# A change to a kernel

A Trainium2 kernel in Tile. Each change is traced through the code before it is run; then its result is given, and at the end why.

## The inputs

From the reference program:

~~~python
D_MODEL = 1024
BATCH = 1
SEQ = 512
DEPTH = 2
POOL_WIDTH = D_MODEL // 4
POOL_WINDOWS = (2, 4, 8, 16)
POOL_GROUPS = len(POOL_WINDOWS)
POOL_GROUP_DIM = POOL_WIDTH // POOL_GROUPS
CONV_WIDTH = D_MODEL // 4
CONV_K = 3
HEAD_DIM = 64
ATTN_HEADS = 8
ATTN_WIDTH = ATTN_HEADS * HEAD_DIM
ROPE_DIM = HEAD_DIM // 4
ROPE_THETA = 500000.0
MOBA_BLOCK = 256
MOBA_TOPK = 3
Q_CHUNK = 32
N_BRANCH = 3
IN_WIDTH = POOL_WIDTH + 3 * CONV_WIDTH + 3 * ATTN_WIDTH + N_BRANCH * D_MODEL
D_FF = -(-8 * D_MODEL // (3 * 256)) * 256
EPS = 1e-6
NEG = -1e30
POS_OFFSET_MAX = 1024
kernel_name = "hybrid_pool_conv_moba_adaln_block"
_drawn_inputs = setup_inputs
def setup_inputs(seed: int = 0) -> dict:
    key = jax.random.key(seed)
    ks = jax.random.split(key, 24)
    L = DEPTH
    def nrm(k, shape, fan_in, gain=1.0):
        return gain * fan_in ** -0.5 * jax.random.normal(k, shape, jnp.float32)
    def gain_init(k, shape):
        return 1.0 + 0.1 * jax.random.normal(k, shape, jnp.float32)
    x = jax.random.normal(ks[0], (BATCH, SEQ, D_MODEL), jnp.float32)
    c = jax.random.normal(ks[1], (BATCH, D_MODEL), jnp.float32)
    positions = (jnp.arange(SEQ, dtype=jnp.int32)[None, :]
                 + jax.random.randint(ks[2], (BATCH, 1), 0, POS_OFFSET_MAX, dtype=jnp.int32))
    return {
        "x": x,
        "c": c,
        "positions": positions,
        "norm1_w": gain_init(ks[3], (L, D_MODEL)),
        "norm2_w": gain_init(ks[4], (L, D_MODEL)),
        "w_ada": nrm(ks[5], (L, D_MODEL, 6 * D_MODEL), D_MODEL, 0.5),
        "b_ada": 0.02 * jax.random.normal(ks[6], (L, 6 * D_MODEL), jnp.float32),
        "w_in": nrm(ks[7], (L, D_MODEL, IN_WIDTH), D_MODEL),
        "pool_w": nrm(ks[8], (L, POOL_GROUPS, POOL_GROUP_DIM, POOL_GROUP_DIM), POOL_GROUP_DIM),
        "pool_scale": gain_init(ks[9], (L, POOL_WIDTH)),
        "conv_w": nrm(ks[10], (L, CONV_K, CONV_WIDTH), CONV_K),
        "q_norm_w": gain_init(ks[11], (L, HEAD_DIM)),
        "k_norm_w": gain_init(ks[12], (L, HEAD_DIM)),
        "p_pool": nrm(ks[13], (L, POOL_WIDTH, D_MODEL), POOL_WIDTH),
        "p_conv": nrm(ks[14], (L, CONV_WIDTH, D_MODEL), CONV_WIDTH),
        "p_attn": nrm(ks[15], (L, ATTN_WIDTH, D_MODEL), ATTN_WIDTH),
        "w_out": nrm(ks[16], (L, D_MODEL, D_MODEL), D_MODEL),
        "w_gate": nrm(ks[17], (L, D_MODEL, D_FF), D_MODEL),
        "w_up": nrm(ks[18], (L, D_MODEL, D_FF), D_MODEL),
        "w_down": nrm(ks[19], (L, D_FF, D_MODEL), D_FF),
    }
def setup_inputs(seed=0):
    import zlib
    import numpy as np
    out = dict(_drawn_inputs(seed))
    spreads = {}
    factors = {'q_norm_w': 8.0, 'k_norm_w': 8.0}
    for name, (base, spread) in spreads.items():
        noise = np.random.default_rng([zlib.crc32(name.encode()), seed]).standard_normal(out[name].shape)
        drawn = base * np.exp(spread * noise) if base else spread * noise
        out[name] = __import__('jax').numpy.asarray(drawn.astype(out[name].dtype))
    for name, factor in factors.items():
        out[name] = (out[name] * factor).astype(out[name].dtype)
    return out
~~~

## The kernel

This version passes the check below. Parts that the changes do not touch are left out, as marked.

~~~python
import math
from collections import deque
from contextlib import ExitStack
import numpy as np
import concourse.bass as bass
import concourse.tile as tile
from concourse import mybir
from concourse._compat import with_exitstack
from concourse.masks import make_identity
F32 = mybir.dt.float32
F32R = mybir.dt.float32r
I32 = mybir.dt.int32
AF = mybir.ActivationFunctionType
ALU = mybir.AluOpType
AX = mybir.AxisListType
PSUM = bass.MemoryType.PSUM
P = 128
D = 1024
S = 512
L = 2
KT = D // P
HEADS = 8
HD = 64
PAIRS = HEADS // 2
TT = S // P
ROPE = HD // 4
HALF = ROPE // 2
THETA = 500000.0
WINDOWS = (2, 4, 8, 16)
NWIN = max(WINDOWS)
BLOCK = 256
DFF = 2816
NF = DFF // P
FH = NF // 2
EPS = 1e-6
NEG = -1e30
SCALE = 1.0 / math.sqrt(HD)
C_BLOCKS = 8
FA = 3
C_N1, C_N2, C_ADA, C_PS, C_CW = 0, 8, 16, 64, 66
C_QK = 72
NCOL = 74
SH1, SC1, G1, SH2, SC2, G2 = range(6)
TWO_PI = 2.0 * math.pi
# ... lines 45 to 47 left out
ROUND = 1.5 * 2.0**23
PI_SAFE = 3.1415925
GATE2 = ([("gate", j) for j in range(6)] + [("attn", 0), ("attn", 1), ("gate", 6), ("gate", 7)]
         + [("attn", j) for j in range(2, 8)])
@with_exitstack
def hybrid_trunk(ctx, tc, xT, ws, ada0, ada, cols, pool_w, qk_w, cT, pos, con, out):
    nc = tc.nc
    V, A, T = nc.vector, nc.scalar, nc.tensor
    const = ctx.enter_context(tc.tile_pool(name="const", bufs=1))
    big = ctx.enter_context(tc.tile_pool(name="big", bufs=46))
    wp = ctx.enter_context(tc.tile_pool(name="wp", bufs=4))
    work = ctx.enter_context(tc.tile_pool(name="work", bufs=2))
    small = ctx.enter_context(tc.tile_pool(name="small", bufs=4))
    psum = ctx.enter_context(tc.tile_pool(name="psum", bufs=4, space=PSUM))
    uid = [0]
    def nm(s):
        uid[0] += 1
        return f"{s}{uid[0]}"
    def bigt(dt=F32R):
        return big.tile([P, S], dt, tag="big", name=nm("big"))
    def tmp():
        return work.tile([P, S], F32, tag="tmp", name=nm("tmp"), bufs=5)
    def ps_mm():
        return psum.tile([P, S], F32, tag="mm", name=nm("mm"), bufs=4)
    def ps_pair():
        return psum.tile([P, 2, S], F32, tag="pair", name=nm("pair"), bufs=2)
    def w4(shape, dt=F32):
        return work.tile(shape, dt, tag="w4", name=nm("w4"), bufs=6)
    def sm(shape, dt=F32, tag="sm", bufs=8):
        return small.tile(shape, dt, tag=tag, name=nm(tag), bufs=bufs)
    f32 = lambda ap: ap.bitcast(F32)
    TICK = 4 * S
    clock = [0, 0]
    fibers = []
    bulk = deque()
    bulk_rate, credit = [0.0], [0.0]
    def run_bulk(amount):
        credit[0] = min(credit[0] + amount, 4.0)
        while bulk and credit[0] >= 0:
            cost, fn = bulk.popleft()
            credit[0] -= cost
            fn()
    def flush_bulk():
        while bulk:
            bulk.popleft()[1]()
    def tick():
        for f in list(fibers):
            f[0] -= 1
            if f[0] <= 0:
                n = next(f[1], None)
                if n is None:
                    fibers.remove(f)
                else:
                    f[0] = n
        run_bulk(bulk_rate[0])
    def drain():
        while fibers:
            tick()
    def matmul(*a, **k):
        tc.keep_in_program_order(T.matmul(*a, **k))
    def transpose(*a):
        tc.keep_in_program_order(T.transpose(*a))
    def mm3(o, lhs, rhs, start, stop, main=True):
        matmul(o, lhs[0], rhs[0], start=start, stop=False)
        matmul(o, lhs[0], rhs[1], start=False, stop=False)
        matmul(o, lhs[1], rhs[0], start=False, stop=stop)
        if main:
            clock[0] += o.shape[-1]
            if clock[0] >= TICK:
                clock[0] -= TICK
                tick()
    def cut(pair, *ix):
        return pair[0][ix], pair[1][ix]
    x = [const.tile([P, S], F32, name=f"x{k}") for k in range(KT)]
    colt = const.tile([P, L, NCOL], F32, name="colt")
    cact = const.tile([P, KT], F32, name="cact")
    cont = const.tile([P, con.shape[1]], F32, name="cont")
    qkw = const.tile([P, L, 2, ROPE], F32, name="qkw")
    post = const.tile([P, TT], I32, name="post")
    A.dma_start(cact, cT)
    A.dma_start(colt, cols)
    INV, M4, M16 = cont[:, 0:2], cont[:, 2:3], cont[:, 3:4]
    INVC = [cont[:, 4:4 + NWIN], cont[:, 4 + NWIN:4 + 2 * NWIN]]
    FREQ = cont[:, 4 + 2 * NWIN:4 + 2 * NWIN + HALF]
    ident = const.tile([P, P], F32, name="ident")
    make_identity(nc, ident)
    ones = const.tile([P, P], F32, name="ones")
    nc.gpsimd.memset(ones, 1.0)
    mask = const.tile([P, P], F32, name="mask")
    nc.gpsimd.memset(mask, 0.0)
    nc.gpsimd.affine_select(out=mask, in_=mask, compare_op=ALU.is_ge, fill=NEG,
                            base=0, pattern=[[-1, P]], channel_multiplier=1)
    epst = const.tile([P, 1], F32, name="epst")
    nc.gpsimd.memset(epst, EPS)
    csil = const.tile([P, KT], F32, name="csil")
    A.activation(csil, cact, AF.Silu)
    chunks = deque()
    for l in range(L):
        off = 0
        for blocks in _plan():
            chunks.append((l, off, len(blocks)))
            off += len(blocks) * P * P
    loaded = deque()
    def load_w():
        l, off, n = chunks.popleft()
        raw = wp.tile([P, C_BLOCKS, P], F32, tag="raw", name=nm("raw"), bufs=3)
        nc.sync.dma_start(raw[:, :n], ws[l, off:off + n * P * P].rearrange("(p b n) -> p b n", p=P, n=P))
        hi = wp.tile([P, C_BLOCKS, P], F32R, tag="whi", name=nm("whi"), bufs=4)
        A.activation(hi[:, :n], raw[:, :n], AF.Copy)
        lo = wp.tile([P, C_BLOCKS, P], F32R, tag="wlo", name=nm("wlo"), bufs=4)
        V.tensor_sub(lo[:, :n], raw[:, :n], f32(hi)[:, :n])
        return hi, lo
    def next_w(ahead=3):
        while chunks and len(loaded) <= ahead:
            loaded.append(load_w())
        return loaded.popleft()
    def wblk(w, b):
        return w[0][:, b, :], w[1][:, b, :]
    def wrow(w, b0):
        return (w[0][:, b0:b0 + 4, :].rearrange("p b n -> p (b n)"),
                w[1][:, b0:b0 + 4, :].rearrange("p b n -> p (b n)"))
    mod = [const.tile([P, 6, KT], F32, name=f"mod{l}") for l in range(L)]
    amod = [[const.tile([P, KT], F32, name=f"am{l}{i}") for i in range(2)] for l in range(L)]
    def fold_scale(l, i, j0, j1):
        part = SC1 if i == 0 else SC2
        nw = colt[:, l, (C_N1 if i == 0 else C_N2) + j0:(C_N1 if i == 0 else C_N2) + j1]
        V.scalar_tensor_tensor(amod[l][i][:, j0:j1], mod[l][:, part, j0:j1], 1.0, nw,
                               op0=ALU.add, op1=ALU.mult)
    def ada_first(j):
        acc = tmp()[:, :2 * P]
        for half in range(2):
            aw = w4([P, KT // 2, 2 * P])
            nc.sync.dma_start(aw, ada0[j, :, half * KT * P:(half + 1) * KT * P]
                              .rearrange("p (k n) -> p k n", n=2 * P))
            for kk in range(KT // 2):
                k = half * KT // 2 + kk
                if k == 0:
                    V.tensor_scalar(acc, aw[:, 0, :], csil[:, 0:1], None, op0=ALU.mult)
                else:
                    V.scalar_tensor_tensor(acc, aw[:, kk, :], csil[:, k:k + 1], acc,
                                           op0=ALU.mult, op1=ALU.add)
        return acc
    def ada_first_cols(j, acc, bank):
        for b in range(2):
            o = bank[:, 2 * j + b:2 * j + b + 1]
            matmul(o, acc[:, b * P:(b + 1) * P], ones[:, 0:1], start=True, stop=True)
            A.activation(mod[0][:, SH1 + b, j:j + 1], o, AF.Identity,
                         bias=colt[:, 0, C_ADA + b * KT + j:C_ADA + b * KT + j + 1])
        nw = colt[:, 0, C_N1 + j:C_N1 + j + 1]
        A.activation(amod[0][0][:, j:j + 1], mod[0][:, SC1, j:j + 1], AF.Identity, scale=nw, bias=nw)
    ada_state = {}
    def ada_step(l, part, k):
        aw = wp.tile([P, D], F32, tag="raw", name=nm("raw"), bufs=3)
        A.dma_start(aw, ada[l, k * P:(k + 1) * P, part * D:(part + 1) * D])
        if k == 0:
            ada_state[l, part] = work.tile([P, KT, P], F32, tag="acc", name=nm("acc"), bufs=1)
        acc = ada_state[l, part].rearrange("p k n -> p (k n)")
        if k == 0:
            V.tensor_scalar(acc, aw, csil[:, 0:1], None, op0=ALU.mult)
        else:
            V.scalar_tensor_tensor(acc, aw, csil[:, k:k + 1], acc, op0=ALU.mult, op1=ALU.add)
    def ada_cols(l, part, half):
        pt = ps_mm().rearrange("p (b n) -> p b n", n=P)
        for b in range(4):
            transpose(pt[:, b, :], ada_state[l, part][:, 4 * half + b, :], ident)
        red = sm([P, 4], tag="mred")
        V.tensor_reduce(red, pt, axis=AX.X, op=ALU.add)
        o = 4 * half
        V.tensor_add(mod[l][:, part, o:o + 4], red, colt[:, l, C_ADA + part * KT + o:C_ADA + part * KT + o + 4])
        if part in (SC1, SC2):
            fold_scale(l, 0 if part == SC1 else 1, o, o + 4)
    def ada_cols_later(l, part):
        for half in range(2):
            ada_cols(l, part, half)
            yield 1
    def ada_tasks(l, parts):
        out = []
        for part in parts:
            for k in range(KT):
                out.append((1.2, lambda part=part, k=k: ada_step(l, part, k)))
            out.append((0.2, lambda part=part: fibers.append([2, ada_cols_later(l, part)])))
        return out
    def table(func, after):
        A.activation(sm([P, 1], tag="tab", bufs=1), after, func)
    cosc = const.tile([P, TT, ROPE], F32, name="cosc")
    sins = const.tile([P, TT, ROPE], F32, name="sins")
    def rotary():
        posf = const.tile([P, TT], F32, name="posf")
        V.tensor_copy(posf, post)
        ang = const.tile([P, TT, HALF], F32, name="ang")
        V.tensor_mul(ang, posf.unsqueeze(2).to_broadcast([P, TT, HALF]),
                     FREQ.unsqueeze(1).to_broadcast([P, TT, HALF]))
        for which in range(2):
            y = sm([P, TT, HALF], tag="rope", bufs=4)
            V.tensor_scalar(y, ang, 1.0 / TWO_PI, 0.25 * which, op0=ALU.mult, op1=ALU.add)
            V.tensor_scalar(y, y, ROUND, ROUND, op0=ALU.add, op1=ALU.subtract)
            r = sm([P, TT, HALF], tag="rope", bufs=4)
            V.scalar_tensor_tensor(r, y, -RED1, ang, op0=ALU.mult, op1=ALU.add)
            V.scalar_tensor_tensor(r, y, -RED2, r, op0=ALU.mult, op1=ALU.add)
            V.scalar_tensor_tensor(r, y, -RED3, r, op0=ALU.mult, op1=ALU.add)
            V.tensor_scalar(r, r, 0.5 * math.pi * which, PI_SAFE, op0=ALU.add, op1=ALU.min)
            V.tensor_scalar(r, r, -PI_SAFE, None, op0=ALU.max)
            dst = (sins, cosc)[which]
            A.activation(dst[:, :, :HALF], r, AF.Sin)
            V.tensor_copy(dst[:, :, HALF:], dst[:, :, :HALF])
    class Norm:
        def __init__(self):
            self.acc = bigt(F32)
            self.last = bigt(F32)
            self.rstd = bigt(F32)
            self.hi = [bigt() for _ in range(KT)]
            self.lo = [bigt() for _ in range(KT)]
        def add(self, k, lo, hi):
            if k == 0:
                A.activation(self.acc[:, lo:hi], x[k][:, lo:hi], AF.Square)
            elif k < KT - 1:
                sq = tmp()
                A.activation(sq[:, lo:hi], x[k][:, lo:hi], AF.Square)
                V.tensor_add(self.acc[:, lo:hi], self.acc[:, lo:hi], sq[:, lo:hi])
            else:
                V.tensor_mul(self.last[:, lo:hi], x[k][:, lo:hi], x[k][:, lo:hi])
        def stat(self, lo, hi, bank):
            matmul(bank[:, lo:hi], ones, self.acc[:, lo:hi], start=True, stop=False)
            matmul(bank[:, lo:hi], ones, self.last[:, lo:hi], start=False, stop=True)
            self.newton(lo, hi, bank)
        def newton(self, lo, hi, bank):
            n = hi - lo
            ss = bank[:, lo:hi]
            y, v, t = tmp(), tmp(), tmp()
            A.activation(y[:, :n], ss, AF.Abs_reciprocal_sqrt, bias=epst, scale=1.0 / D)
            V.tensor_scalar(v[:, :n], ss, 1.0 / D, EPS, op0=ALU.mult, op1=ALU.add)
            V.tensor_mul(t[:, :n], v[:, :n], y[:, :n])
            V.scalar_tensor_tensor(t[:, :n], t[:, :n], -0.5, y[:, :n], op0=ALU.mult, op1=ALU.mult)
            V.scalar_tensor_tensor(self.rstd[:, lo:hi], t[:, :n], 1.5, y[:, :n],
                                   op0=ALU.add, op1=ALU.mult)
            self.y = y
        def apply(self, l, i, k, lo, hi):
            a = amod[l][i][:, k:k + 1]
            sh = mod[l][:, SH1 if i == 0 else SH2, k:k + 1]
            t = tmp()
            V.scalar_tensor_tensor(t[:, lo:hi], x[k][:, lo:hi], a, self.rstd[:, lo:hi],
                                   op0=ALU.mult, op1=ALU.mult)
            A.activation(self.hi[k][:, lo:hi], t[:, lo:hi], AF.Identity, bias=sh)
            V.scalar_tensor_tensor(self.lo[k][:, lo:hi], t[:, lo:hi], sh,
                                   f32(self.hi[k])[:, lo:hi], op0=ALU.add, op1=ALU.subtract)
        def apply_first(self, k):
            xn, t = bigt(F32), tmp()
            nc.gpsimd.tensor_mul(xn, x[k], self.rstd)
            a, sh = amod[0][0][:, k:k + 1], mod[0][:, SH1, k:k + 1]
            A.activation(self.hi[k], xn, AF.Identity, scale=a, bias=sh)
            A.activation(t, xn, AF.Identity, scale=a, bias=sh)
            V.tensor_sub(self.lo[k], t, f32(self.hi[k]))
        def k(self, k):
            return self.hi[k], self.lo[k]
    def split_from(src, scale=None):
        hi, lo = bigt(), bigt()
        if scale is None:
            A.activation(hi, src, AF.Copy)
            V.tensor_sub(lo, src, f32(hi))
        else:
            A.activation(hi, src, AF.Copy, scale=scale)
            V.scalar_tensor_tensor(lo, src, scale, f32(hi), op0=ALU.mult, op1=ALU.subtract)
        return hi, lo
    HALVES = [(k, h * BLOCK, (h + 1) * BLOCK) for h in range(2) for k in range(2)]
    REST = [(k, 0, S) for k in range(2, KT)]
    def rsqrt_small(ss, shape, n):
        v, y, t = sm(shape, tag="rq", bufs=3), sm(shape, tag="rq", bufs=3), sm(shape, tag="rq", bufs=3)
        V.tensor_scalar(v, ss, 1.0 / n, EPS, op0=ALU.mult, op1=ALU.add)
        yi = y.bitcast(I32)
        V.tensor_scalar(yi, v.bitcast(I32), 1, None, op0=ALU.arith_shift_right)
        V.tensor_scalar(yi, yi, -1.0, float(0x5F3759DF), op0=ALU.mult, op1=ALU.add)
        for _ in range(4):
            V.tensor_mul(t, v, y)
            V.scalar_tensor_tensor(t, t, -0.5, y, op0=ALU.mult, op1=ALU.mult)
            V.scalar_tensor_tensor(y, t, 1.5, y, op0=ALU.add, op1=ALU.mult)
        return y
    def qk_evac(which, qk, ss, t, src):
        A.activation(qk[t][:, which], src.rearrange("p (h d) -> p h d", d=HD), AF.Copy)
        sq = tmp()
        A.activation(sq, src, AF.Square)
        V.tensor_reduce(ss[:, t, which, :], sq.rearrange("p (h d) -> p h d", d=HD), axis=AX.X, op=ALU.add)
    def rope_tables(l):
        wc, wsn = sm([P, TT, 2, ROPE], tag="rtab", bufs=2), sm([P, TT, 2, ROPE], tag="rtab", bufs=2)
        for o, src in ((wc, cosc), (wsn, sins)):
            V.tensor_mul(o, src.unsqueeze(2).to_broadcast([P, TT, 2, ROPE]),
                         qkw[:, l].unsqueeze(1).to_broadcast([P, TT, 2, ROPE]))
        return wc, wsn
    def rope(qk, t, wc, wsn):
        shape = [P, 2, HEADS, ROPE]
        r = tmp()
        rot = r[:, :2 * P].rearrange("p (w h d) -> p w h d", h=HEADS, d=ROPE)
        crs = r[:, 2 * P:].rearrange("p (w h d) -> p w h d", h=HEADS, d=ROPE)
        q = qk[t][:, :, :, 0:ROPE]
        V.tensor_mul(rot, q, wc[:, t].unsqueeze(2).to_broadcast(shape))
        V.tensor_mul(crs, q, wsn[:, t].unsqueeze(2).to_broadcast(shape))
        V.tensor_sub(q[:, :, :, 0:HALF], rot[:, :, :, 0:HALF], crs[:, :, :, HALF:ROPE])
        V.tensor_add(q[:, :, :, HALF:ROPE], rot[:, :, :, HALF:ROPE], crs[:, :, :, 0:HALF])
    def to_features(l, qk, which, hp):
        pt = ps_mm()
        for t in range(TT):
            transpose(pt[:, t * P:(t + 1) * P],
                      qk[t][:, which, 2 * hp:2 * hp + 2, :].rearrange("p h d -> p (h d)"), ident)
        return split_from(pt, scale=colt[:, l, C_QK + which:C_QK + which + 1])
    GAP = (2, 3, 3, 3)
    WAIT = (2, 3, 3, 3)
    def unit(hp, i, q, k, v, y, nrq, prq):
# ... lines 354 to 393 left out
        ph, pl = w4([P, i + 1, 2, P], F32R), w4([P, i + 1, 2, P], F32R)
        for aa in ([0, 1],) if i < 2 else ([0], [1]):
            tp = ps_mm().rearrange("p (j a q) -> p j a q", a=len(aa), q=P)[:, :i + 1]
            for a in aa:
                for j in range(i + 1):
                    transpose(tp[:, j, a - aa[0], :], pr[a][:, j * P:(j + 1) * P], ident)
            dst = (slice(None), slice(None), slice(aa[0], aa[-1] + 1))
            A.activation(ph[dst], tp, AF.Copy)
            V.tensor_sub(pl[dst], tp, f32(ph)[dst])
        yield 2
        po = ps_mm()
        for j in range(i + 1):
            mm3(po[:, :2 * P], cut(v[hp], slice(None), j),
                (ph[:, j].rearrange("p a q -> p (a q)"), pl[:, j].rearrange("p a q -> p (a q)")),
                j == 0, j == i, main=False)
        c = slice(i * P, (i + 1) * P)
        for a in range(2):
            r = slice(a * HD, (a + 1) * HD)
            A.activation(y[0][r, c], po[r, a * P:(a + 1) * P], AF.Copy)
            V.tensor_sub(y[1][r, c], po[r, a * P:(a + 1) * P], f32(y[0])[r, c])
    def start(gen):
        n = next(gen, None)
        if n is not None:
            fibers.append([n, gen])
    def attention(l, qk, v, nrq, prq, y_attn):
        for hp in range(PAIRS):
            q, k = to_features(l, qk, 0, hp), to_features(l, qk, 1, hp)
            y = bigt(), bigt()
            y_attn.append(y)
            yield 2
            for i in range(TT):
                start(unit(hp, i, q, k, v, y, nrq, prq))
                if i < TT - 1:
                    yield GAP[i]
            yield 1
    scratch = ps_pair()
    norm = Norm()
    table(AF.Abs_reciprocal_sqrt, csil[:, 0:1])
    for k in range(KT):
        nc.sync.dma_start(x[k], xT[k * P:(k + 1) * P, :])
        sq = tmp()
        A.activation(sq, x[k], AF.Square)
        if k % 2 == 0:
            even = sq
        else:
            V.tensor_add(sq, even, sq)
            matmul(scratch[:, 0], ones, sq, start=(k == 1), stop=(k == KT - 1))
    norm.newton(0, S, scratch[:, 0])
    acc = [ada_first(0), ada_first(1)]
    ada_first_cols(0, acc[0], scratch[:, 1])
    norm.apply_first(0)
    for t, src in ((cont, con), (qkw, qk_w), (post, pos)):
        A.dma_start(t, src)
    for l in range(L):
        col = lambda c, n=1: colt[:, l, c:c + n]
        pair_a, pair_b = ps_pair(), scratch
        q_ps = [pair_a[:, 0], pair_a[:, 1], pair_b[:, 0], ps_mm()]
        f_ps = [ps_mm(), ps_mm(), ps_mm()]
        held = {}
        for n, (k, lo, hi) in enumerate([(k, 0, S) for k in range(KT)] if l == 0 else HALVES + REST):
            if k not in held:
                held[k] = next_w()
            if l == 0:
                if k + 2 < KT:
                    acc.append(ada_first(k + 2))
                if k + 1 < KT:
                    ada_first_cols(k + 1, acc[k + 1], scratch[:, 1])
                    norm.apply_first(k + 1)
            elif n == 2:
                norm.stat(BLOCK, S, bank)
                for kk, l2, h2 in HALVES[2:] + REST:
                    norm.apply(l, 0, kk, l2, h2)
            w = held[k]
            h = norm.k(k)
            for t in range(lo // P, hi // P):
                mm3(q_ps[t], cut(h, slice(None), slice(t * P, (t + 1) * P)), wrow(w, 0), k == 0, k == KT - 1)
            for z in range(3):
                mm3(f_ps[z][:, lo:hi], wblk(w, 4 + z), cut(h, slice(None), slice(lo, hi)),
                    k == 0 and lo == 0, k == KT - 1)
        del held
        if l == 0:
            rotary()
        qk = [w4([P, 2, HEADS, HD]) for _ in range(TT)]
        ss = sm([P, TT, 2, HEADS], tag="ssq", bufs=1)
        for t in range(TT):
            qk_evac(0, qk, ss, t, q_ps[t])
        def feature_tile(o, w):
            for k in range(KT):
                mm3(o, wblk(w, k), norm.k(k), k == 0, k == KT - 1)
        def wide():
            pr = ps_pair()
            groups = [pr[:, 0], pr[:, 1], ps_mm(), ps_mm()]
            for c in range(4):
                w = next_w()
                for kk in range(2):
                    k = 2 * c + kk
                    for t in range(TT):
                        mm3(groups[t], cut(norm.k(k), slice(None), slice(t * P, (t + 1) * P)),
                            wrow(w, 4 * kk), k == 0, k == KT - 1)
            return groups
        def winbuf():
            return work.tile([P, NWIN + S], F32, tag="win", name=nm("win"), bufs=3)
        pw = {}
        def pool_weights():
            pwr = work.tile([P, 2, P], F32, tag="pwr", name=nm("pwr"), bufs=1)
            nc.gpsimd.memset(pwr, 0.0)
            for g in range(4):
                r = slice((g % 2) * HD, (g % 2 + 1) * HD)
                A.dma_start(pwr[r, g // 2, r], pool_w[l, g])
            pw["h"] = work.tile([P, 2, P], F32R, tag="pwh", name=nm("pwh"), bufs=1)
            pw["l"] = work.tile([P, 2, P], F32R, tag="pwl", name=nm("pwl"), bufs=1)
            A.activation(pw["h"], pwr, AF.Copy)
            V.tensor_sub(pw["l"], pwr, f32(pw["h"]))
        pooled = {}
        def pool_chain(j, src):
            u = winbuf()
            nc.gpsimd.memset(u[:, :NWIN], 0.0)
            A.activation(u[:, NWIN:], src, AF.Copy)
            cur = [u]
            sides = []
            def step(shift):
                if len(sides) < 2:
                    b_ = winbuf()
                    nc.gpsimd.memset(b_[:, :NWIN], 0.0)
                    sides.append(b_)
                else:
                    b_ = sides[0] if cur[0] is sides[1] else sides[1]
                a_ = cur[0]
                lo = NWIN - shift
                if (j, shift) in ((0, 2), (1, 8)):
                    V.scalar_tensor_tensor(b_[:, NWIN:], a_[:, lo:lo + S], M4 if j == 0 else M16,
                                           a_[:, NWIN:], op0=ALU.mult, op1=ALU.add)
                else:
                    V.tensor_add(b_[:, NWIN:], a_[:, lo:lo + S], a_[:, NWIN:])
                cur[0] = b_
            def finish():
                s_ = cur[0][:, NWIN:]
                po = tmp()
                V.scalar_tensor_tensor(po[:, NWIN:], s_[:, NWIN:], INV[:, j:j + 1], u[:, 2 * NWIN:],
                                       op0=ALU.mult, op1=ALU.subtract)
                V.tensor_mul(po[:, :NWIN], s_[:, :NWIN], INVC[j])
                V.tensor_sub(po[:, :NWIN], po[:, :NWIN], u[:, NWIN:2 * NWIN])
                pooled[j] = split_from(po)
            for shift in ((1, 2) if j == 0 else (1, 2, 4, 8)):
                bulk.append((0.6, lambda shift=shift: step(shift)))
            bulk.append((1.5, finish))
        cv = {}
        def conv_chain(j, z):
            def go():
                c = bigt(F32)
                cv[j] = c
                A.activation(c, z[:, NWIN:], AF.Copy, scale=col(C_CW + 2 * 2 + j))
                V.scalar_tensor_tensor(c, z[:, NWIN - 1:NWIN - 1 + S], col(C_CW + 2 + j), c,
                                       op0=ALU.mult, op1=ALU.add)
                V.scalar_tensor_tensor(c, z[:, NWIN - 2:NWIN - 2 + S], col(C_CW + j), c,
                                       op0=ALU.mult, op1=ALU.add)
            bulk.append((1.3, go))
        bulk_rate[0] = 1.4
        pool_chain(0, f_ps[0])
        uc = [bigt(F32), None]
        A.activation(uc[0], f_ps[2], AF.Copy)
        bulk.append((0.4, pool_weights))
        pool1 = bigt(F32)
        A.activation(pool1, f_ps[1], AF.Copy)
        for j in range(2):
            if j == 1:
                pu = ps_mm()
                feature_tile(pu, next_w())
                uc[1] = bigt(F32)
                A.activation(uc[1], pu, AF.Copy)
            pc = ps_mm()
            feature_tile(pc, next_w())
            flush_bulk()
            z = winbuf()
            nc.gpsimd.memset(z[:, NWIN - 2:NWIN], 0.0)
            V.tensor_mul(z[:, NWIN:], pc, uc[j])
            conv_chain(j, z)
            if j == 1:
                bulk.append((0, lambda: pool_chain(1, pool1)))
        k_ps = wide()
        for t in range(TT):
            qk_evac(1, qk, ss, t, k_ps[t])
        flush_bulk()
        y_pool, y_conv = [], []
        wc, wsn = rope_tables(l)
        rs = []
        nrq, prq = sm([P, TT, HEADS], tag="nrq", bufs=2), sm([P, TT, HEADS], tag="nrq", bufs=2)
        def rstds():
            y = rsqrt_small(ss, [P, TT, 2, HEADS], HD)
            rs.append(y)
            V.tensor_scalar(nrq, y[:, :, 0], -SCALE, None, op0=ALU.mult)
            V.tensor_scalar(prq, y[:, :, 0], SCALE, None, op0=ALU.mult)
        def scale_k(t):
            V.tensor_mul(qk[t][:, 1], qk[t][:, 1], rs[0][:, t, 1].unsqueeze(2).to_broadcast([P, HEADS, HD]))
# ... lines 588 to 590 left out
        pb = ps_mm()
        feature_tile(pb, next_w())
        V.tensor_mul(cv[0], pb, cv[0])
        y_conv.append(split_from(cv[0]))
        for j in range(2):
            pp = ps_mm()
            mm3(pp, (pw["h"][:, j, :], pw["l"][:, j, :]), pooled[j], True, True)
            y_pool.append(split_from(pp, scale=col(C_PS + j)))
        pb = ps_mm()
        feature_tile(pb, next_w())
        V.tensor_mul(cv[1], pb, cv[1])
        y_conv.append(split_from(cv[1]))
        v_ps = wide()
        v = [(bigt().rearrange("p (t d) -> p t d", d=P), bigt().rearrange("p (t d) -> p t d", d=P))
             for _ in range(PAIRS)]
        for t in range(TT):
            for hp in range(PAIRS):
                src = v_ps[t][:, hp * P:(hp + 1) * P]
                A.activation(v[hp][0][:, t], src, AF.Copy)
                V.tensor_sub(v[hp][1][:, t], src, f32(v[hp][0])[:, t])
        flush_bulk()
        m01, y_attn = [], []
        fibers.append([1, attention(l, qk, v, nrq, prq, y_attn)])
        if l == 0:
            bulk.extend(ada_tasks(0, (G1, SC2, SH2)))
            bulk_rate[0] = 0.5
        def gate():
            g = ps_mm()
            feature_tile(g, next_w())
            sg = bigt(F32)
            A.activation(sg, g, AF.Sigmoid)
            return sg
        pcw = None
        for j in range(KT):
            s0, s1 = gate(), gate()
# ... lines 626 to 655 left out
        if l == 0:
            flush_bulk()
        def residual(k, src, lo, hi, part):
            V.scalar_tensor_tensor(x[k][:, lo:hi], src, mod[l][:, part, k:k + 1], x[k][:, lo:hi],
                                   op0=ALU.mult, op1=ALU.add)
        def tail(src_of, wblk_of, part, nk, nrm, last, lead=None):
            for n in range(KT - 2):
                o = ps_mm()
# ... lines 664 to 670 left out
            for h in range(2):
                c = slice(h * BLOCK, (h + 1) * BLOCK)
                for n in (KT - 2, KT - 1):
# ... lines 674 to 677 left out
                    if nrm is not None:
                        nrm.add(n, h * BLOCK, (h + 1) * BLOCK)
                        if h == 1 and n == KT - 2:
                            lead()
                    if last:
                        nc.sync.dma_start(out[n * P:(n + 1) * P, c], x[n][:, c])
        class Blocks:
            def __init__(self, per):
                self.per, self.w = per, {}
            def __call__(self, n, k):
                b = n * self.per + k
                c = b // C_BLOCKS
                if c not in self.w:
                    self.w[c] = next_w()
                return wblk(self.w[c], b % C_BLOCKS)
        def lead(nrm, ll, i, bank):
            def go():
                nrm.stat(0, BLOCK, bank)
                for k, lo, hi in HALVES[:2]:
                    nrm.apply(ll, i, k, lo, hi)
            return go
        n2 = Norm()
        table(AF.Abs_reciprocal_sqrt, t[:, 0:1])
        bank = ps_pair()[:, 0]
        tail(lambda k: merged[k], Blocks(KT), G1, KT, n2, False, lead(n2, l, 1, bank))
        norm = n2
        pair_a = ps_pair()
        f_ps = [ps_mm(), ps_mm(), ps_mm(), ps_mm(), pair_a[:, 0], pair_a[:, 1]]
        for fh in range(2):
            act = []
            def glu(g, u):
                t = tmp()
                A.activation(t, g, AF.Silu)
                V.tensor_mul(t, u, t)
                act.append(split_from(t))
            j0 = 0
            if fh == 0:
                j0 = FA
                held = {}
                for n, (k, lo, hi) in enumerate(HALVES + REST):
                    if n == 2:
                        norm.stat(BLOCK, S, bank)
                        table(AF.Silu, norm.y[:, 0:1])
                        for kk, l2, h2 in HALVES[2:] + REST:
                            norm.apply(l, 1, kk, l2, h2)
                    if k not in held:
                        held[k] = next_w()
                    for z in range(2 * FA):
                        mm3(f_ps[z][:, lo:hi], wblk(held[k], z), cut(norm.k(k), slice(None), slice(lo, hi)),
                            k == 0 and lo == 0, k == KT - 1)
                del held
                for z in range(FA):
# ... lines 730 to 762 left out
def _blocks(w):
    k, n = w.shape
    return w.reshape(k // P, P, n // P, P).transpose(0, 2, 1, 3)
# ... lines 766 to 791 left out
def _stream(**w):
    w = {m: _blocks(v) for m, v in w.items()}
    return np.concatenate([np.stack([w[m][k, n] for m, k, n in chunk], axis=1).reshape(-1)
                           for chunk in _plan()])
def _columns(v):
    return np.asarray(v).reshape(-1, P).T
def _constants():
    con = np.zeros((P, 4 + 2 * NWIN + HALF), np.float32)
    for j in range(2):
        for p in range(P):
            w = WINDOWS[2 * j + p // HD]
            con[p, j] = 1.0 / w
            con[p, 4 + j * NWIN:4 + (j + 1) * NWIN] = 1.0 / np.minimum(np.arange(NWIN) + 1, w)
    con[:, 2] = np.arange(P) >= HD
    con[:, 3] = np.arange(P) >= HD
    con[:, 4 + 2 * NWIN:] = np.float32(THETA) ** (-np.arange(0, ROPE, 2, dtype=np.float32) / ROPE)
    return con
def _qk_columns(w):
    v = np.concatenate([np.ones(ROPE, np.float32), w[ROPE:]])
    return np.concatenate([v, v])[:, None]
# ... lines 812 to 830 left out
def kernel(**inputs):
    import concourse.bacc as bacc
    from concourse.bass_utils import run_bass_kernel_spmd
    arrays = _layout({k: np.asarray(v) for k, v in inputs.items()})
    nc = bacc.Bacc("TRN2", target_bir_lowering=False, num_devices=1)
    args = {k: nc.dram_tensor(f"in_{k}", v.shape, mybir.dt.from_np(v.dtype), kind="ExternalInput").ap()
            for k, v in arrays.items()}
    out = nc.dram_tensor("out_0", (D, S), F32, kind="ExternalOutput").ap()
    with tile.TileContext(nc) as tc:
        hybrid_trunk(tc, out=out, **args)
    r = run_bass_kernel_spmd(nc, [{f"in_{k}": v for k, v in arrays.items()}], core_ids=[0])
    return np.ascontiguousarray(r.results[0]["out_0"].T).reshape(1, S, D)
~~~

## The check

Each version is built for the chip and then run in the instruction-level simulator with its race detector on. The run must end, and the outputs must be finite and agree with the reference within bounds. A version can fail by a data race, a semaphore race, a deadlock, NaN or inf, wrong values, a read of memory that it has not written, or a refusal by the build. The simulator fills memory that was never written with NaN and refuses most reads of bytes that still belong to an earlier tile. Tile gives a tile its slot at its first write; tiles of one tag take their slots in the order in which the code first writes them, while other ready work may be reordered; a deadlock over slots is found when the kernel is built. The race detector takes semaphore waits and drains, with what follows from them, as order. Queue order serves between TensorE's matmuls and transposes, except in the row-tile case below; on another engine it does not order a compute instruction's write after an earlier compute instruction's read, whatever the distance. It also counts as data races, when nothing orders them, two engines on one PSUM bank and 32-partition quadrant, reads included; two matmuls from different row tiles of one tiling mode into one bank and quadrant; and two Pool instructions in which different Q7 cores both read or both write the same 16 partitions, the cores being counted from each operand's start partition. A wait on an engine's compute instruction covers its earlier compute instructions. Most reads of SBUF or PSUM bytes last written under another tensor's name are refused, padding included.

## Change 1, to the kernel above

~~~diff
--- before.py
+++ after.py
@@ -1,6 +1,6 @@
 import math
 from collections import deque
-from contextlib import ExitStack
+from contextlib import ExitStack, nullcontext
 import numpy as np
 import concourse.bass as bass
 import concourse.tile as tile
@@ -54,7 +54,7 @@
     nc = tc.nc
     V, A, T = nc.vector, nc.scalar, nc.tensor
     const = ctx.enter_context(tc.tile_pool(name="const", bufs=1))
-    big = ctx.enter_context(tc.tile_pool(name="big", bufs=46))
+    big = ctx.enter_context(tc.tile_pool(name="big", bufs=47))
     wp = ctx.enter_context(tc.tile_pool(name="wp", bufs=4))
     work = ctx.enter_context(tc.tile_pool(name="work", bufs=2))
     small = ctx.enter_context(tc.tile_pool(name="small", bufs=4))
@@ -148,16 +148,18 @@
             chunks.append((l, off, len(blocks)))
             off += len(blocks) * P * P
     loaded = deque()
+    hold = [None]
     def load_w():
         l, off, n = chunks.popleft()
-        raw = wp.tile([P, C_BLOCKS, P], F32, tag="raw", name=nm("raw"), bufs=3)
+        raw = wp.tile([P, C_BLOCKS, P], F32, tag="raw", name=nm("raw"), bufs=2)
         nc.sync.dma_start(raw[:, :n], ws[l, off:off + n * P * P].rearrange("(p b n) -> p b n", p=P, n=P))
-        hi = wp.tile([P, C_BLOCKS, P], F32R, tag="whi", name=nm("whi"), bufs=4)
+        hi = wp.tile([P, C_BLOCKS, P], F32R, tag="whi", name=nm("whi"), bufs=5)
         A.activation(hi[:, :n], raw[:, :n], AF.Copy)
-        lo = wp.tile([P, C_BLOCKS, P], F32R, tag="wlo", name=nm("wlo"), bufs=4)
-        V.tensor_sub(lo[:, :n], raw[:, :n], f32(hi)[:, :n])
+        lo = wp.tile([P, C_BLOCKS, P], F32R, tag="wlo", name=nm("wlo"), bufs=5)
+        with tc.issue_after(hold[0].ins) if hold[0] is not None else nullcontext():
+            V.tensor_sub(lo[:, :n], raw[:, :n], f32(hi)[:, :n])
         return hi, lo
-    def next_w(ahead=3):
+    def next_w(ahead=4):
         while chunks and len(loaded) <= ahead:
             loaded.append(load_w())
         return loaded.popleft()
@@ -174,7 +176,7 @@
         V.scalar_tensor_tensor(amod[l][i][:, j0:j1], mod[l][:, part, j0:j1], 1.0, nw,
                                op0=ALU.add, op1=ALU.mult)
     def ada_first(j):
-        acc = tmp()[:, :2 * P]
+        acc = bigt(F32)[:, :2 * P]
         for half in range(2):
             aw = w4([P, KT // 2, 2 * P])
             nc.sync.dma_start(aw, ada0[j, :, half * KT * P:(half + 1) * KT * P]
@@ -197,7 +199,7 @@
         A.activation(amod[0][0][:, j:j + 1], mod[0][:, SC1, j:j + 1], AF.Identity, scale=nw, bias=nw)
     ada_state = {}
     def ada_step(l, part, k):
-        aw = wp.tile([P, D], F32, tag="raw", name=nm("raw"), bufs=3)
+        aw = wp.tile([P, D], F32, tag="raw", name=nm("raw"), bufs=2)
         A.dma_start(aw, ada[l, k * P:(k + 1) * P, part * D:(part + 1) * D])
         if k == 0:
             ada_state[l, part] = work.tile([P, KT, P], F32, tag="acc", name=nm("acc"), bufs=1)
@@ -248,7 +250,7 @@
             V.tensor_scalar(r, r, 0.5 * math.pi * which, PI_SAFE, op0=ALU.add, op1=ALU.min)
             V.tensor_scalar(r, r, -PI_SAFE, None, op0=ALU.max)
             dst = (sins, cosc)[which]
-            A.activation(dst[:, :, :HALF], r, AF.Sin)
+            tc.keep_in_program_order(A.activation(dst[:, :, :HALF], r, AF.Sin))
             V.tensor_copy(dst[:, :, HALF:], dst[:, :, :HALF])
     class Norm:
         def __init__(self):
@@ -288,7 +290,7 @@
             V.scalar_tensor_tensor(t[:, lo:hi], x[k][:, lo:hi], a, self.rstd[:, lo:hi],
                                    op0=ALU.mult, op1=ALU.mult)
             A.activation(self.hi[k][:, lo:hi], t[:, lo:hi], AF.Identity, bias=sh)
-            V.scalar_tensor_tensor(self.lo[k][:, lo:hi], t[:, lo:hi], sh,
+            return V.scalar_tensor_tensor(self.lo[k][:, lo:hi], t[:, lo:hi], sh,
                                    f32(self.hi[k])[:, lo:hi], op0=ALU.add, op1=ALU.subtract)
         def apply_first(self, k):
             xn, t = bigt(F32), tmp()
@@ -308,8 +310,13 @@
             A.activation(hi, src, AF.Copy, scale=scale)
             V.scalar_tensor_tensor(lo, src, scale, f32(hi), op0=ALU.mult, op1=ALU.subtract)
         return hi, lo
-    HALVES = [(k, h * BLOCK, (h + 1) * BLOCK) for h in range(2) for k in range(2)]
-    REST = [(k, 0, S) for k in range(2, KT)]
+    def second(nrm, l, i, bank):
+        hold[0] = None
+        nrm.stat(BLOCK, S, bank)
+        for k, lo, hi in HALVES[3:] + REST:
+            nrm.apply(l, i, k, lo, hi)
+    HALVES = [(k, h * BLOCK, (h + 1) * BLOCK) for h in range(2) for k in range(3)]
+    REST = [(k, 0, S) for k in range(3, KT)]
     def rsqrt_small(ss, shape, n):
         v, y, t = sm(shape, tag="rq", bufs=3), sm(shape, tag="rq", bufs=3), sm(shape, tag="rq", bufs=3)
         V.tensor_scalar(v, ss, 1.0 / n, EPS, op0=ALU.mult, op1=ALU.add)
@@ -403,7 +410,7 @@
         yield 2
         po = ps_mm()
         for j in range(i + 1):
-            mm3(po[:, :2 * P], cut(v[hp], slice(None), j),
+            mm3(po[:, :2 * P], cut(v[j], slice(None), slice(hp * P, (hp + 1) * P)),
                 (ph[:, j].rearrange("p a q -> p (a q)"), pl[:, j].rearrange("p a q -> p (a q)")),
                 j == 0, j == i, main=False)
         c = slice(i * P, (i + 1) * P)
@@ -431,7 +438,7 @@
     table(AF.Abs_reciprocal_sqrt, csil[:, 0:1])
     for k in range(KT):
         nc.sync.dma_start(x[k], xT[k * P:(k + 1) * P, :])
-        sq = tmp()
+        sq = bigt(F32)
         A.activation(sq, x[k], AF.Square)
         if k % 2 == 0:
             even = sq
@@ -439,9 +446,10 @@
             V.tensor_add(sq, even, sq)
             matmul(scratch[:, 0], ones, sq, start=(k == 1), stop=(k == KT - 1))
     norm.newton(0, S, scratch[:, 0])
-    acc = [ada_first(0), ada_first(1)]
-    ada_first_cols(0, acc[0], scratch[:, 1])
-    norm.apply_first(0)
+    acc = [ada_first(j) for j in range(3)]
+    for j in range(2):
+        ada_first_cols(j, acc[j], scratch[:, 1])
+        norm.apply_first(j)
     for t, src in ((cont, con), (qkw, qk_w), (post, pos)):
         A.dma_start(t, src)
     for l in range(L):
@@ -453,20 +461,17 @@
         for n, (k, lo, hi) in enumerate([(k, 0, S) for k in range(KT)] if l == 0 else HALVES + REST):
             if k not in held:
                 held[k] = next_w()
-            if l == 0:
-                if k + 2 < KT:
-                    acc.append(ada_first(k + 2))
-                if k + 1 < KT:
-                    ada_first_cols(k + 1, acc[k + 1], scratch[:, 1])
-                    norm.apply_first(k + 1)
-            elif n == 2:
-                norm.stat(BLOCK, S, bank)
-                for kk, l2, h2 in HALVES[2:] + REST:
-                    norm.apply(l, 0, kk, l2, h2)
+            if l == 0 and k + 3 < KT:
+                acc.append(ada_first(k + 3))
+            if l > 0 and n == 1:
+                second(norm, l, 0, bank)
             w = held[k]
             h = norm.k(k)
             for t in range(lo // P, hi // P):
                 mm3(q_ps[t], cut(h, slice(None), slice(t * P, (t + 1) * P)), wrow(w, 0), k == 0, k == KT - 1)
+            if l == 0 and k + 2 < KT:
+                ada_first_cols(k + 2, acc[k + 2], scratch[:, 1])
+                norm.apply_first(k + 2)
             for z in range(3):
                 mm3(f_ps[z][:, lo:hi], wblk(w, 4 + z), cut(h, slice(None), slice(lo, hi)),
                     k == 0 and lo == 0, k == KT - 1)
@@ -485,14 +490,12 @@
             groups = [pr[:, 0], pr[:, 1], ps_mm(), ps_mm()]
             for c in range(4):
                 w = next_w()
-                for kk in range(2):
+                order = [(kk, t) for kk in range(2) for t in range(TT)]
+                for kk, t in sorted(order, key=lambda o: o[1]) if c == 3 else order:
                     k = 2 * c + kk
-                    for t in range(TT):
-                        mm3(groups[t], cut(norm.k(k), slice(None), slice(t * P, (t + 1) * P)),
-                            wrow(w, 4 * kk), k == 0, k == KT - 1)
+                    mm3(groups[t], cut(norm.k(k), slice(None), slice(t * P, (t + 1) * P)),
+                        wrow(w, 4 * kk), k == 0, k == KT - 1)
             return groups
-        def winbuf():
-            return work.tile([P, NWIN + S], F32, tag="win", name=nm("win"), bufs=3)
         pw = {}
         def pool_weights():
             pwr = work.tile([P, 2, P], F32, tag="pwr", name=nm("pwr"), bufs=1)
@@ -506,33 +509,24 @@
             V.tensor_sub(pw["l"], pwr, f32(pw["h"]))
         pooled = {}
         def pool_chain(j, src):
-            u = winbuf()
-            nc.gpsimd.memset(u[:, :NWIN], 0.0)
-            A.activation(u[:, NWIN:], src, AF.Copy)
+            u = bigt(F32)
+            A.activation(u, src, AF.Copy)
             cur = [u]
-            sides = []
             def step(shift):
-                if len(sides) < 2:
-                    b_ = winbuf()
-                    nc.gpsimd.memset(b_[:, :NWIN], 0.0)
-                    sides.append(b_)
+                a_, b_ = cur[0], bigt(F32)
+                V.tensor_copy(b_[:, :shift], a_[:, :shift])
+                if (j, shift) in ((0, 2), (1, 8)):
+                    V.scalar_tensor_tensor(b_[:, shift:], a_[:, :S - shift], M4 if j == 0 else M16,
+                                           a_[:, shift:], op0=ALU.mult, op1=ALU.add)
                 else:
-                    b_ = sides[0] if cur[0] is sides[1] else sides[1]
-                a_ = cur[0]
-                lo = NWIN - shift
-                if (j, shift) in ((0, 2), (1, 8)):
-                    V.scalar_tensor_tensor(b_[:, NWIN:], a_[:, lo:lo + S], M4 if j == 0 else M16,
-                                           a_[:, NWIN:], op0=ALU.mult, op1=ALU.add)
-                else:
-                    V.tensor_add(b_[:, NWIN:], a_[:, lo:lo + S], a_[:, NWIN:])
+                    V.tensor_add(b_[:, shift:], a_[:, :S - shift], a_[:, shift:])
                 cur[0] = b_
             def finish():
-                s_ = cur[0][:, NWIN:]
-                po = tmp()
-                V.scalar_tensor_tensor(po[:, NWIN:], s_[:, NWIN:], INV[:, j:j + 1], u[:, 2 * NWIN:],
+                s_, po = cur[0], tmp()
+                V.scalar_tensor_tensor(po[:, NWIN:], s_[:, NWIN:], INV[:, j:j + 1], u[:, NWIN:],
                                        op0=ALU.mult, op1=ALU.subtract)
                 V.tensor_mul(po[:, :NWIN], s_[:, :NWIN], INVC[j])
-                V.tensor_sub(po[:, :NWIN], po[:, :NWIN], u[:, NWIN:2 * NWIN])
+                V.tensor_sub(po[:, :NWIN], po[:, :NWIN], u[:, :NWIN])
                 pooled[j] = split_from(po)
             for shift in ((1, 2) if j == 0 else (1, 2, 4, 8)):
                 bulk.append((0.6, lambda shift=shift: step(shift)))
@@ -542,11 +536,10 @@
             def go():
                 c = bigt(F32)
                 cv[j] = c
-                A.activation(c, z[:, NWIN:], AF.Copy, scale=col(C_CW + 2 * 2 + j))
-                V.scalar_tensor_tensor(c, z[:, NWIN - 1:NWIN - 1 + S], col(C_CW + 2 + j), c,
-                                       op0=ALU.mult, op1=ALU.add)
-                V.scalar_tensor_tensor(c, z[:, NWIN - 2:NWIN - 2 + S], col(C_CW + j), c,
-                                       op0=ALU.mult, op1=ALU.add)
+                A.activation(c, z, AF.Copy, scale=col(C_CW + 2 * 2 + j))
+                for shift, w in ((1, C_CW + 2), (2, C_CW)):
+                    V.scalar_tensor_tensor(c[:, shift:], z[:, :S - shift], col(w + j), c[:, shift:],
+                                           op0=ALU.mult, op1=ALU.add)
             bulk.append((1.3, go))
         bulk_rate[0] = 1.4
         pool_chain(0, f_ps[0])
@@ -564,9 +557,8 @@
             pc = ps_mm()
             feature_tile(pc, next_w())
             flush_bulk()
-            z = winbuf()
-            nc.gpsimd.memset(z[:, NWIN - 2:NWIN], 0.0)
-            V.tensor_mul(z[:, NWIN:], pc, uc[j])
+            z = bigt(F32)
+            V.tensor_mul(z, pc, uc[j])
             conv_chain(j, z)
             if j == 1:
                 bulk.append((0, lambda: pool_chain(1, pool1)))
@@ -601,16 +593,10 @@
         V.tensor_mul(cv[1], pb, cv[1])
         y_conv.append(split_from(cv[1]))
         v_ps = wide()
-        v = [(bigt().rearrange("p (t d) -> p t d", d=P), bigt().rearrange("p (t d) -> p t d", d=P))
-             for _ in range(PAIRS)]
-        for t in range(TT):
-            for hp in range(PAIRS):
-                src = v_ps[t][:, hp * P:(hp + 1) * P]
-                A.activation(v[hp][0][:, t], src, AF.Copy)
-                V.tensor_sub(v[hp][1][:, t], src, f32(v[hp][0])[:, t])
+        v = [split_from(o) for o in v_ps]
         flush_bulk()
         m01, y_attn = [], []
-        fibers.append([1, attention(l, qk, v, nrq, prq, y_attn)])
+        fibers.append([3, attention(l, qk, v, nrq, prq, y_attn)])
         if l == 0:
             bulk.extend(ada_tasks(0, (G1, SC2, SH2)))
             bulk_rate[0] = 0.5
@@ -688,13 +674,13 @@
                 b = n * self.per + k
                 c = b // C_BLOCKS
                 if c not in self.w:
-                    self.w[c] = next_w()
+                    self.w[c] = next_w(2 if n >= KT - 2 else 4)
                 return wblk(self.w[c], b % C_BLOCKS)
         def lead(nrm, ll, i, bank):
             def go():
                 nrm.stat(0, BLOCK, bank)
-                for k, lo, hi in HALVES[:2]:
-                    nrm.apply(ll, i, k, lo, hi)
+                for k, lo, hi in HALVES[:3]:
+                    hold[0] = nrm.apply(ll, i, k, lo, hi)
             return go
         n2 = Norm()
         table(AF.Abs_reciprocal_sqrt, t[:, 0:1])
@@ -715,11 +701,9 @@
                 j0 = FA
                 held = {}
                 for n, (k, lo, hi) in enumerate(HALVES + REST):
-                    if n == 2:
-                        norm.stat(BLOCK, S, bank)
+                    if n == 1:
+                        second(norm, l, 1, bank)
                         table(AF.Silu, norm.y[:, 0:1])
-                        for kk, l2, h2 in HALVES[2:] + REST:
-                            norm.apply(l, 1, kk, l2, h2)
                     if k not in held:
                         held[k] = next_w()
                     for z in range(2 * FA):
~~~

### Trace

1. Hunks in order.
- Import of `nullcontext`; `big` goes from 46 to 47 slots.
- `load_w`: `raw` 3 to 2, `whi` and `wlo` 4 to 5, `issue_after` around the `lo` subtraction; `next_w` looks ahead 4.
- `ada_first`: `acc` moves from `tmp` to `big`. `ada_step`: `raw` 2.
- `rotary`: the Sin activations are pinned. `apply` returns its last instruction.
- New `second`; `HALVES` covers three k, `REST` starts at 3.
- `unit`: the V operand is indexed by token tile, columns `hp * P`.
- First norm: `sq` in `big`; three `ada_first` up front; columns run two k ahead.
- `wide`: last chunk ordered by t. Tag `win` is gone; pool and conv chains use unpadded `big` tiles.
- `v` is four `split_from` pairs; the attention fiber starts at 3.
- `Blocks` uses lookahead 2 for the last two n; `lead` does three k and sets `hold`; FFN calls `second` at n = 1.

2. Space, per partition: `big` +2048, `raw` -4096, `whi` and `wlo` +8192, `win` 3 x 528 x 4 = -6336. The sum is -192 bytes, so the change does not outgrow the old total.

3. Do five weight slots suffice with lookahead 4? A pop at c has c..c+4 loaded, and c+4 takes the slot of c-1. In the l = 1 loop c0 is used at n = 0 and n = 3. At n = 1 the load of c5 waits for c0; n = 1, 2, 3 use c1, c2 and c0, all loaded. At n = 4 and 5, c1 and c2 are used again, still without c5. Nothing circular. `raw` with two slots only delays c7 behind c5.

4. Down tail, 11 blocks per n. Blocks 66 to 87 lie in c8, c9, c10 and serve both halves. c8 is popped at n = 5 (block 64), loading up to c12. At n = 6 and 7 `next_w(2)` finds 4 and then 3 loaded and loads nothing. Thus c8 to c12 fill the five slots, and c13 follows the last use of c8. This closes.

5. Could `issue_after` form a cycle? `hold[0]` is the apply of k = 2, first half. It needs the first-half statistics, and `lead` runs at h = 1 after every h = 0 residual. The remaining tail blocks are already in `self.w`. Loads with `hold` set come in the next phase. `second` clears it. No edge returns to the held instruction.

6. `table(AF.Silu, norm.y[:, 0:1])` now follows eight applies, each with a `tmp`, while `y` holds one of five `tmp` slots. The table read needs only `y`, so it is ready before any apply, and four other slots turn over meanwhile.

7. First loop: `acc` has 3 entries; k appends k+3, and `acc[k + 2]` exists. `apply_first(k + 2)` at k = 5 gives 7, and k = 0, 1 are done up front. `scratch[:, 1]` holds only single-column matmuls and `q_ps[2]` is the other bank. The Trainium skill's PSUM page says `first_mm` clears bits, not data, so finished columns survive. `w4` takes 3 x 2 = 6 of its 6 slots and frees them as the products end.

8. Pool step: columns below `shift` are copied and the rest is `a[t-shift] + a[t]`, as zero padding gave. The masked step adds 0 on the lower partitions. `finish` writes all 512 columns of `po`. Conv: `ACT` writes all of `c`, and shifts 1 and 2 add from column `shift`. Every byte is written under its own name first.

9. Values of V: `v[j]` has tokens of tile j on partitions and 512 feature columns; `slice(hp * P, (hp + 1) * P)` is what `v[hp][.][:, j]` held. `wide` at c = 3 visits (0,t), (1,t), so k = 7 stays last in each group. Values hold. `split_from` takes one PSUM input and one SBUF input in the subtraction, which is legal.

10. Does the new V layout change lifetimes? Before, `v[hp]` was last read by units of pair hp, so two `big` tiles left per finished pair. Now `cut(v[j], ..., slice(hp * P, ...))` reads `v[0]` in every unit of every pair. All 8 tiles live until pair 3 ends. The slots grew by one only. The live count needs a walk.

11. Fiber times. One tick is 2048 columns, four mm3 of 512; a `gate()` is 8 mm3, 2 ticks. Attention per pair: 2 + 2 + 3 + 3 + 1 = 11 ticks. With start 3, pairs begin at 3, 14, 25, 36. The unprinted projections of one j presumably take 2 pool and 2 conv mm3, 1 tick; that part is left out. One j is then 5 ticks and the first gate loop 40.

12. `big` tiles live when pair 3 calls `to_features` at tick 36, in j = 7: norm hi/lo 16 (later gates read them), V 8, `y_pool` and `y_conv` 8, `y_attn` of pairs 0 to 2 6, new q and k 4. That is 42, and the m01 results for j = 0 to 6 make 49, against 47. The same walk on the old code, start 1, tick 34: V 4 (pairs 2, 3), m01 6 and up to two gates: 16 + 4 + 8 + 6 + 4 + 8 = 46, equal to its 46 slots.

13. If projections did not tick, the first loop would take 32 ticks. Then at six gates of `GATE2`, about tick 44: 16 + V 8 + y 8 + q/k 4 + m01 8 + gates 6 = 50, again above 47. The old layout there gives 44. The finding does not hinge on that tick.

14. Can reordering free a slot? Slots of one tag are given in code order, so gates behind q and k wait too. TensorE work is pinned by `keep_in_program_order`, and pair 3's score matmuls need q and k. The tiles that could leave (`y_pool`, `y_conv`, norm, V) have their last reads in matmuls behind those. That is a cycle over `big`.

15. By its data the pinned Sin depends on `post`, `cont` and `ang` only, none of which needs later matmuls. That closes.

16. Weighing: values, weight slots, PSUM use and space close. The one fault found is the longer life of the 8 V tiles against a single added slot, a slot deadlock met at build. It rests partly on the gate loop left out (what m01 occupies, how many ticks pass), so some doubt stays. The forecast is a deadlock.

Verdict before the run: it deadlocks (chance of passing: 42 in 100).

### Result

The version deadlocked.

~~~text
DeadlockException: Deadlock detected!
Tile big443_2141 (needed by I-2355, InstTensorTensor from kernel.py::420) is waiting for a slot of tag 'big' of pool 'big' (bufs=47); all of that tag's slots are held by big10_121, big11_122, big12_123, big13_124, big14_125, big15_126, big16_127, big17_128, big18_129, big196_1035, big197_1036, big199_1043, big19_130, big200_1044, big202_1051, big203_1052, big209_1093, big20_131, big210_1094, big226_1220, big227_1221, big228_1224, big229_1225, big230_1228, big231_1229, big232_1232, big233_1233, big243_1280, big254_1313, big255_1314, big283_1442, big313_1594, big341_1692, big342_1693, big369_182 [cut]
Tile acc505_2437 (needed by I-2438, InstTensorScalarPtr from kernel.py::208) is waiting for a slot of tag 'acc' of pool 'work' (bufs=1); all of that tag's slots are held by acc334_1660.
Tile raw532_2551 (needed by I-2552, InstDMACopy from kernel.py::203) is waiting for a slot of tag 'raw' of pool 'wp' (bufs=2); all of that tag's slots are held by raw504_2435, raw510_2479.
Tile mm507_2462 (needed by I-2463, InstMatmult from kernel.py::109) is waiting for a slot of tag 'mm' of pool 'psum' (bufs=4); all of that tag's slots are held by mm480_2337, mm484_2350, mm500_2422, mm506_2451.
Tile whi511_2481 (needed by I-2482, InstActivation from kernel.py::157) is waiting for a slot of tag 'whi' of pool 'wp' (bufs=5); all of that tag's slots are held by whi432_2110, whi447_2157, whi464_2243, whi482_2340, whi502_2425.
If the tiles on a line above must be live at the same time, raise bufs= for their tag or give some of them another tag.
  line 823, in kernel: with tile.TileContext(nc) as tc:
~~~

## Trying a fix

Step 10 found it. `big443` is the second half of `y`, refused at line 420 in `unit`; all 47 slots are held, `big226` to `big233` being the eight V tiles. It likely strikes in pair 2 already, before pair 3.

~~~diff
--- before.py
+++ after.py
@@ -411,5 +411,5 @@
         po = ps_mm()
         for j in range(i + 1):
-            mm3(po[:, :2 * P], cut(v[j], slice(None), slice(hp * P, (hp + 1) * P)),
+            mm3(po[:, :2 * P], cut(v[hp], slice(None), j),
                 (ph[:, j].rearrange("p a q -> p (a q)"), pl[:, j].rearrange("p a q -> p (a q)")),
                 j == 0, j == i, main=False)
@@ -594,5 +594,11 @@
         y_conv.append(split_from(cv[1]))
         v_ps = wide()
-        v = [split_from(o) for o in v_ps]
+        v = [(bigt().rearrange("p (t d) -> p t d", d=P), bigt().rearrange("p (t d) -> p t d", d=P))
+             for _ in range(PAIRS)]
+        for t in range(TT):
+            for hp in range(PAIRS):
+                src = v_ps[t][:, hp * P:(hp + 1) * P]
+                A.activation(v[hp][0][:, t], src, AF.Copy)
+                V.tensor_sub(v[hp][1][:, t], src, f32(v[hp][0])[:, t])
         flush_bulk()
         m01, y_attn = [], []
~~~

V by pair frees two tiles after each pair, so pair 2 needs about 44 where it needed 48. The narrowest place is likely the last gate of the first loop: norm 16, branches 8, V 4, `y` 6, q and k 4, sums 8 and one gate make 47 of 47. No space is added. The margin rests on left-out lines, and `raw` with two slots beside the `acc` tiles could hide a second deadlock; a pass is still likelier. Chance of passing: 75 in 100.

The patched version passed the check.

The run confirms that V grouped by head pair fits in 47 slots at build and keeps the values right; the patched version was not run on a chip. It cures the fault, but gives up one part of the change, V by token tile through `split_from`. The rest of the change stands. That the stop came in pair 2, and the counts 44, 48 and 47, rest on the left-out gate loop and stay unconfirmed.

## Why change 1 failed

A tile keeps its slot until its last use is done. Before the change each V tile was read for one `hp` only, so two slots came back with each finished pair, in time for the later outputs `y`. After it, `v[0]` was read for all four pairs.

The blocked subtraction reads `po`, so that PSUM bank stayed taken, and matmuls kept in program order, with the last reads of held tiles, likely stood behind it.

On a chip. The build stops while the instructions are being ordered, so no program exists and nothing reaches a chip.

The trace in hindsight. The forecast of a deadlock was right, and step 10 decided it: "All 8 tiles live until pair 3 ends". Step 14 misses the blocked tile: it closes the cycle with "pair 3's score matmuls need q and k", while the message has a `y[1]` tile waiting in the last subtraction of a unit. The sums in 12 (42, 49, 46) add up, but the snapshots differ: the old one counts two gates, the new one none, and neither counts pair 3's `y`. Steps 11 to 13 rest on the left-out gate loop, and 4 assumes 11 blocks per n in left-out lines. The message settles the shortage of slots but does not confirm 49. The patched version bears out the V lifetime as the fault, with the 47 slots kept.

To carry over. When tiles are regrouped along another axis, find the last reader of each new tile and recount the live tiles of the tag at the late trips of the consuming loop, including outputs not yet written, even where the number of tiles is unchanged.
